# A change to a kernel

A Trainium2 kernel in Tile. Each change is traced through the code before it is run; then its result is given, and at the end why.

## The inputs

From the reference program:

~~~python
D_MODEL = 1024
BATCH = 1
SEQ = 2048
DEPTH = 1
DEC_BATCH = 1
DEC_SEQ = 64
PAST_LEN = 2048
CHUNK = 64
HEAD_DIM = 64
SSM_WIDTH = D_MODEL // 2
SSM_HEADS = SSM_WIDTH // HEAD_DIM
SSM_GROUPS = 2
D_STATE = 128
CONV_W = 4
CONV_DIM = SSM_WIDTH + 2 * SSM_GROUPS * D_STATE
ATTN_WIDTH = D_MODEL - SSM_WIDTH
ATTN_HEADS = ATTN_WIDTH // HEAD_DIM
KV_HEADS = 2
Q_PER_KV = ATTN_HEADS // KV_HEADS
WINDOW = 128
WIN_CHUNKS = WINDOW // CHUNK
D_FF = 256 * math.ceil(8 * D_MODEL / (3 * 256))
IN_COLS = SSM_WIDTH + CONV_DIM + SSM_HEADS + ATTN_WIDTH + 2 * KV_HEADS * HEAD_DIM
V_COL_START = IN_COLS - KV_HEADS * HEAD_DIM
LN_EPS = 1e-5
RMS_EPS = 1e-5
DEEPNORM_ALPHA = (2.0 * DEPTH) ** 0.25
DEEPNORM_BETA = (8.0 * DEPTH) ** -0.25
kernel_name = 'hymba_ssd_swa_sink_alibi_deepnorm_stream_step'
~~~

The reference program's inputs, by name, type and shape:

~~~text
x_prompt: float32 [1, 2048, 1024]
x_sample: float32 [1, 64, 1024]
state_conv: float32 [1, 1, 3, 1024]
state_ssm: float32 [1, 1, 8, 64, 128]
cache_k: float32 [1, 1, 128, 2, 64]
cache_v: float32 [1, 1, 128, 2, 64]
w_in: float32 [1, 1024, 2312]
conv_w: float32 [1, 4, 1024]
conv_b: float32 [1, 1024]
dt_bias: float32 [1, 8]
a_log: float32 [1, 8]
d_skip: float32 [1, 8]
ssm_norm_w: float32 [1, 512]
attn_sinks: float32 [1, 8]
w_out: float32 [1, 1024, 1024]
ln1_g: float32 [1, 1024]
ln1_b: float32 [1, 1024]
w_gate: float32 [1, 1024, 2816]
w_up: float32 [1, 1024, 2816]
w_down: float32 [1, 2816, 1024]
ln2_g: float32 [1, 1024]
ln2_b: float32 [1, 1024]
~~~

## The kernel

This version passes the check below. Parts that the changes do not touch are left out, as marked.

~~~python
import math
from contextlib import ExitStack
from itertools import zip_longest
import concourse.bass as bass
import concourse.tile as tile
from concourse import mybir
from concourse.bass_isa import ReduceOp
from concourse.masks import make_identity
from concourse._compat import with_exitstack
F16 = mybir.dt.float16
BF16 = mybir.dt.bfloat16
F32 = mybir.dt.float32
U32 = mybir.dt.uint32
I32 = mybir.dt.int32
AF = mybir.ActivationFunctionType
ALU = mybir.AluOpType
AX = mybir.AxisListType
PSUM = bass.MemoryType.PSUM
DRAM = bass.MemoryType.DRAM
P = 128
D = 1024
KC = D // P
SEQ = 2048
DSEQ = 64
BLK = 256
NB = SEQ // BLK
DFF = 2816
NF = DFF // P
NP_ = NF // 2
NH = 8
XB = 8
HI = {}
LO = {}
AT = (4,6,7,8)
ALPHA = 2.0 ** 0.25
LN_EPS = 1e-5
RMS_EPS = 1e-5
COL_X, COL_B, COL_C, COL_DT, COL_Q, COL_K = 512, 1024, 1280, 1536, 1544, 2056
VO = 128
DTO = 256
KVW = 264
BK, BV, BQ, BX, BB, BC, BZ = 8, 8, 4, 2, 6, 7, 0
TP = 1.0 / 3.0
@with_exitstack
def layer_kernel(ctx: ExitStack, tc: tile.TileContext, I, O, consts):
    nc = tc.nc
    V, S, G, T, Q = nc.vector, nc.scalar, nc.gpsimd, nc.tensor, nc.sync
    cp = ctx.enter_context(tc.tile_pool(name="cp", bufs=1))
    small = ctx.enter_context(tc.tile_pool(name="small", bufs=4))
    es_w = ExitStack()
    ap_ = es_w.enter_context(tc.tile_pool(name="apool", bufs=9, side="right"))
    dp = ctx.enter_context(tc.tile_pool(name="dp", bufs=1, space=DRAM))
    psm = ctx.enter_context(tc.tile_pool(name="psm", bufs=2, space=PSUM))
    xp = I["x_prompt"].rearrange("b l d -> (b l) d")
    xs = I["x_sample"].rearrange("b l d -> (b l) d")
    def pool(name, stack, **kw):
        return stack.enter_context(tc.tile_pool(name=name, reuse_waits="tile", **kw))
    def bc_ap(ap1d, n):
        return bass.AP(tensor=ap1d.tensor, offset=ap1d.offset, ap=[[0, P], [1, n]])
    def scale_from(amax, inv, s, top=2.0 ** 13, tag="", ps=None):
        pm = small.tile([P, 1], F32, tag="pm" + tag, name="pm")
        if ps is None:
            G.partition_all_reduce(pm, amax, P, ReduceOp.absmax)
        else:
            T.matmul(ps, amax.to_broadcast([P, P]), ident, start=True, stop=True)
            V.tensor_reduce(out=pm, in_=ps, op=ALU.max, axis=AX.X)
        scale_bits(pm, inv, s, top, tag)
    def max3():
        return psx[0].tile([P, P], F32, tag="max", name="pmx")
    psx = []
    def scale_bits(pm, inv, s, top=2.0 ** 13, tag=""):
        pb = small.tile([P, 1], F32, tag="pb" + tag, name="pb")
        V.tensor_scalar(out=pb.bitcast(U32), in0=pm.bitcast(U32), scalar1=0x7F000000, scalar2=0x7F000000,
                        op0=ALU.bitwise_and, op1=ALU.bitwise_xor)
        V.tensor_scalar(out=s, in0=pb, scalar1=2.0 ** 60, scalar2=top, op0=ALU.min, op1=ALU.mult)
        V.reciprocal(inv, s)
    def absmax(out, in_):
        ax = {2: AX.X, 3: AX.XY, 4: AX.XYZ}[len(in_.shape)]
        V.tensor_reduce(out=out, in_=in_, op=ALU.max, axis=ax, apply_absolute_value=True)
    def rsqrt(v, y, n, L=P, tag="rsw"):
        w = small.tile([P, 4], F32, tag=tag, name="rsw")[:L, :n]
        V.tensor_scalar(out=y.bitcast(I32), in0=v.bitcast(I32), scalar1=1, scalar2=None,
                        op0=ALU.arith_shift_right)
        V.tensor_scalar(out=y.bitcast(I32), in0=y.bitcast(I32), scalar1=-1, scalar2=0x5F3759DF,
                        op0=ALU.mult, op1=ALU.add)
        for _ in range(3):
            V.tensor_tensor(out=w, in0=y, in1=y, op=ALU.mult)
            V.scalar_tensor_tensor(out=w, in0=w, scalar=-0.5, in1=v, op0=ALU.mult, op1=ALU.mult)
            V.scalar_tensor_tensor(out=y, in0=w, scalar=1.5, in1=y, op0=ALU.add, op1=ALU.mult)
    def rsqrt1(v, eps, y, L=P):
        w = small.tile([P, 1], F32, tag="rsw1", name="rsw1")[:L]
        V.tensor_scalar(out=v, in0=v, scalar1=eps, scalar2=0.5, op0=ALU.add, op1=ALU.mult)
        V.tensor_scalar(out=y.bitcast(I32), in0=v.bitcast(I32), scalar1=1, scalar2=None,
                        op0=ALU.arith_shift_right)
        V.tensor_scalar(out=y.bitcast(I32), in0=y.bitcast(I32), scalar1=-1, scalar2=0x5EF759DF - 2 ** 31,
                        op0=ALU.mult, op1=ALU.add)
        for _ in range(3):
            V.scalar_tensor_tensor(out=w, in0=y, scalar=v, in1=y, op0=ALU.mult, op1=ALU.mult)
            V.scalar_tensor_tensor(out=y, in0=w, scalar=-1.5, in1=y, op0=ALU.add, op1=ALU.mult)
    def mm3(out, lh, ll, rh, rl, start=True, stop=True, resume=False):
        kw = {"skip_group_check": True} if resume else {}
        T.matmul(out, lh, rh, start=start, stop=False, **kw)
        T.matmul(out, lh, rl, start=False, stop=False, **kw)
        T.matmul(out, ll, rh, start=False, stop=stop, **kw)
    es_a, es_e = ExitStack(), ExitStack()
    ea = pool("ea", es_a, bufs=1, side="right")
    def load_x(src, r0, n, b):
        L = min(n, P)
        ts_ = []
        for t in range((n + P - 1) // P):
            if n < P:
                xt = [ea.tile([P, 512], F32, tag="tmp", bufs=4, name=f"x{b}_{t}_{kk}") for kk in range(2)]
                for kk in range(2):
                    Q.dma_start(out=xt[kk][:L], in_=src[r0:r0 + L, kk * 512:kk * 512 + 512])
            else:
                x_ = ea.tile([P, D], F32, tag="x", bufs=2, name=f"x{b}_{t}")
# ... lines 117 to 120 left out
    def scale_x(ts_, n, ps=None):
        L = min(n, P)
        am = small.tile([P, 2], F32, tag="xam", name="xam")
# ... lines 124 to 130 left out
        am1 = small.tile([P, 1], F32, tag="am", name="am1")
        V.tensor_tensor(out=am1, in0=am[:, 0:1], in1=am[:, 1:2], op=ALU.max)
        xinv = small.tile([P, 2], F32, tag="xinv", name="xinv")
        scale_from(am1, xinv[:, 0:1], xinv[:, 1:2], tag="x", ps=ps)
        return ts_, xinv
    def split_x(ts_, xinv, n, b, parts=False, ps=None):
        L = min(n, P)
        w = min(n, BLK)
        xs_ = [[ea.tile([P, 4, w], F16, tag=f"xh{w}", bufs=XB if w == BLK else 4, name=f"x{b}_{hl}_{kk}")
                for kk in range(2)] for hl in range(2)]
        def part(t, kk):
                xt = ts_[t]
                pt = (ps or psm).tile([P, 4, P], F32, tag="sm" if ps else "mm", name="ptx")
                for k in range(4):
                    T.transpose(pt[:, k, :L], xt[kk][:L, k * P:k * P + P], ident[:L, :L])
                h = xs_[0][kk][:, :, t * P:t * P + L]
                lo = xs_[1][kk][:, :, t * P:t * P + L]
                S.activation(h, pt[:, :, :L], AF.Identity, scale=xinv[:, 1:2])
                V.scalar_tensor_tensor(out=lo, in0=pt[:, :, :L], scalar=xinv[:, 1:2], in1=h,
                                       op0=ALU.mult, op1=ALU.subtract)
# ... lines 151 to 158 left out
    def fetch_w(i, rawp):
        raw = rawp.tile([P, KC, KVW], F32, tag="raw", name=f"raw{i}")
# ... lines 161 to 181 left out
    ident = cp.tile([P, P], F32, name="ident")
    make_identity(nc, ident)
    invw = cp.tile([P, 9], F32, name="invw")
    wsc = cp.tile([P, 9], F32, name="wsc")
    ones = cp.tile([P, 1], F32, name="ones")
    G.memset(ones, 1.0)
    nd = [dp.tile([P, 2, D], F32, name=f"nd{b}", tag=f"nd{b}") for b in range(NB + 1)]
    hd = [[dp.tile([P, 2, 4, P], F16, name=f"hd{b}_{i}", tag=f"hd{b}_{i}") for i in range(8)] for b in range(NB)]
    hds = dp.tile([P, 2, 2, 4, DSEQ], F16, name="hds", tag="hds")
    wsd = [[[dp.tile([P, 2, 4, P], F16, name=f"ws{p}_{m}_{i}", tag=f"ws{p}_{m}_{i}") for i in range(8)]
            for m in range(2)] for p in range(NP_)]
    mix = [dp.tile([P, 2, 2, 2, 4, P] if b < NB else [P, 2, 1, 2, 4, DSEQ], F16, name=f"mix{b}", tag=f"mix{b}")
# ... lines 194 to 198 left out
    def load_w(i, raw):
        w = 256 if i < 8 else KVW
        am = small.tile([P, 1], F32, tag="am", name="am")
        wt = ap_.tile([P, 2, KC, KVW], F16, tag="A", name=f"w{i}")
# ... lines 203 to 219 left out
    ixs = [cp.tile([P, 9], F32, name=f"ix{i}") for i in range(2)]
    xh0 = [split_x(*x_first[0], DSEQ, NB, ps=pss)]
    def first_w(i, raw):
        wA[i] = load_w(i, raw)
        if i == 8:
            xh0.append(split_x(*x_first[1], BLK, 0, ps=pss))
        for j in range(2):
            V.tensor_tensor(out=ixs[j][:, i:i + 1], in0=invw[:, i:i + 1], in1=x_first[j][1][:, 0:1], op=ALU.mult)
    first_w(8, raw8)
    first_w(6, raw6)
    vc = e1.tile([P, P], F32, tag="v", bufs=5, name="vc")
    Q.dma_start(out=vc, in_=I["cache_v"].rearrange("o b t g d -> (o b t) (g d)"))
    vmc = small.tile([P, 1], F32, tag="vmx", bufs=8, name="vmc")
    absmax(vmc, vc)
    ss = ea.tile([P, 4, P], F32, tag="tmp", bufs=4, name="ss")
    Q.dma_start(out=ss, in_=I["state_ssm"].rearrange("o b (j h) p n -> (o b h p) j n", h=2))
    first_w(7, fetch_w(7, rawp))
    triu = e1.tile([P, P], F32, name="triu")
    Q.dma_start(out=triu, in_=consts["triu"])
    abias = e1.tile([P, 4, 192], F32, name="abias")
    sel = cp.tile([P, NH], BF16, name="sel")
# ... lines 241 to 244 left out
    par = cp.tile([P, 84], F32, name="par")
    dts_b = cp.tile([P, NH], F32, name="dtb")
    a_neg = cp.tile([P, NH], F32, name="a_neg")
    dcol = cp.tile([P, 4], F32, name="dcol")
    sink = cp.tile([P, 4], F32, name="sink")
    invm = cp.tile([P, 9], F32, name="invm")
    hsc = cp.tile([P, 2], F32, name="hsc")
    eps = cp.tile([P, 1], F32, name="eps")
    G.memset(eps, 1.0)
    CW = lambda i, c: par[:, i * 8 + c:i * 8 + c + 1]
    CB = lambda c: par[:, 32 + c:33 + c]
    NW = lambda c: par[:, 40 + c:41 + c]
    G1 = par[:, 44:52]
    B1 = par[:, 52:60]
    with tc.tile_pool(name="ld", bufs=1) as ld:
        rows = ld.tile([P, P], F32, name="rows")
# ... lines 261 to 266 left out
        pp = psc.tile([P, P], F32, tag="at", name="pp")
# ... lines 268 to 270 left out
        hv = ld.tile([P, 4, NH], F32, name="hv")
# ... lines 272 to 281 left out
        gm = ld.tile([P, 2], F32, name="gm")
        absmax(gm[:, 0:1], G1)
        absmax(gm[:, 1:2], B1)
        gm2 = ld.tile([P, 2], F32, name="gm2")
        G.partition_all_reduce(gm2, gm, P, ReduceOp.absmax)
        hb = ld.tile([P, 1], F32, name="hb")
# ... lines 288 to 292 left out
    if True:
        def proj_pair(i, xh, n, cols=(0, 1)):
            w = wA[i]
            ps = psm.tile([P, 2, 256], F32, tag="mm", name=f"mm{i}")
            for c in cols:
                for k in range(KC):
                    mm3(ps[:, c, :n], w[:, 0, k, c * P:c * P + P], w[:, 1, k, c * P:c * P + P],
                        xh(0, k, 0, n), xh(1, k, 0, n), start=(k == 0), stop=(k == KC - 1))
            return ps
        def softplus_da(dtr, n, dt, dA):
            sh = [P, 2, NH]
            na = small.tile(sh, F32, tag="sp1", name="na")[:, :n]
            V.scalar_tensor_tensor(out=na, in0=dtr, scalar=-1.0, in1=dtr, op0=ALU.mult, op1=ALU.min)
            u = small.tile(sh, F32, tag="sp2", name="u")[:, :n]
            S.activation(u, na, AF.Exp)
            r = small.tile(sh, F32, tag="sp3", name="r")[:, :n]
            V.tensor_scalar(out=r, in0=u, scalar1=2.0, scalar2=None, op0=ALU.add)
            V.reciprocal(r, r)
            s_ = small.tile(sh, F32, tag="sp4", name="s_")[:, :n]
            V.tensor_tensor(out=s_, in0=u, in1=r, op=ALU.mult)
            t = small.tile(sh, F32, tag="sp5", name="t")[:, :n]
            V.tensor_tensor(out=t, in0=s_, in1=s_, op=ALU.mult)
            q = small.tile(sh, F32, tag="sp6", name="q")[:, :n]
# ... lines 316 to 321 left out
        def in_proj(b, st, xh, ixw):
            sample = b == NB
            n = DSEQ if sample else BLK
            L = min(n, P)
# ... lines 326 to 329 left out
            kT = e1.tile([P, P + BLK], F32, tag="kT", bufs=2, name=f"kT{b}")
            if not sample and b > 0:
                G.tensor_copy(kT[:, :P], st["prev"]["kT"][:, BLK:BLK + P])
            if sample:
                kc_ = e1.tile([P, P], F32, tag="v", bufs=5, name="kc_")
                Q.dma_start(out=kc_[:, :P], in_=I["cache_k"].rearrange("o b t g d -> (o b t) (g d)"))
                pk = psc.tile([P, 512], F32, tag="at", name="pk")
# ... lines 337 to 339 left out
            psv = psm.tile([P, 512], F32, tag="mm", name="psv").rearrange("p (t c) -> p t c", t=2)
# ... lines 341 to 344 left out
            dtr = small.tile([P, 2, NH], F32, tag="dtr", name="dtr")
            for t in range(nt):
# ... lines 347 to 350 left out
                v = e1.tile([P, P], F32, tag="v", bufs=5, name=f"v{b}_{t}")
# ... lines 352 to 355 left out
                vmx = small.tile([P, 1], F32, tag="vmx", bufs=8, name="vmx")
# ... lines 357 to 360 left out
            dt = small.tile([P, 2, NH], F32, tag="dt", name="dt")
            dA = small.tile([P, 2, NH], F32, tag="dA", name="dA")
# ... lines 363 to 366 left out
            bm_ = small.tile([P, 1], F32, tag="bm", name="bm")
# ... lines 368 to 371 left out
            msc = small.tile([P, 1], F32, tag="msc", name="msc")
            if sample or b == 0:
                scale_from(bm_, invm[:, b:b + 1], msc, tag="m")
            xT = e1.tile([P, 4, BLK], F32, tag="xT", bufs=2, name=f"xT{b}")
            bcT = e1.tile([P, 4, BLK], F32, tag="bcT", bufs=2, name=f"bcT{b}")
            hist = small.tile([P, 3, 8], F32, tag="hist", bufs=3, name=f"hist{b}")
            for i, (wi, dst, c2) in enumerate(((6, bcT, 0), (7, bcT, 2), (2, xT, 0), (3, xT, 2))):
# ... lines 379 to 381 left out
                cin = ea.tile([P, 2, BLK + 3], F32, tag="cin", bufs=4, name=f"cin{b}_{i}")
# ... lines 383 to 385 left out
                cc = ea.tile([P, 2, BLK], F32, tag="tmp", bufs=4, name="cc")[:, :, :n]
# ... lines 387 to 391 left out
                th = ea.tile([P, 2, BLK], F32, tag="tmp", bufs=4, name="th")[:, :, :n]
# ... lines 393 to 395 left out
            zs = e1.tile([P, 4, BLK], F32, tag="zs", bufs=2, name=f"zs{b}")
            for i in range(2):
                yield
                ps = proj_pair(i, xh, n)
                zt = ea.tile([P, 2, BLK], F32, tag="tmp", bufs=4, name="zt")[:, :, :n]
                th = ea.tile([P, 2, BLK], F32, tag="tmp", bufs=4, name="zth")[:, :, :n]
# ... lines 402 to 406 left out
            for i in range(2):
                yield
                ps = proj_pair(4 + i, xh, n)
                q = e1.tile([P, 4, 2, 64], F32, tag="q", bufs=4, name=f"q{b}_{i}")
# ... lines 411 to 415 left out
        def mixers(st, Sst):
            b, n = st["b"], st["n"]
            L, nt = st["L"], st["nt"]
            for t in range(nt):
                my = eb.tile([P, 2, 4, L], F16, tag="my", bufs=4, name=f"my{b}_{t}")
                late = (st["bm"], b) if t == 0 and not st["sample"] and b else None
                Sst = ssd_tile(t, L, st["xT"], st["bcT"], st["zs"], st["dt"], st["dA"], Sst, my, st["msc"], late)
                Q.dma_start(out=mix[b][:, 0, t], in_=my)
            for t in range(nt):
                mo = eb.tile([P, 2, 4, L], F16, tag="mo", bufs=3, name=f"mo{b}_{t}")
# ... lines 426 to 429 left out
        def softplus_da_L(dtr, dt, dA, L):
            G.memset(dtr[:, 1], 0.0)
            G.memset(dtr[64:, 0], 0.0)
            softplus_da(dtr, 2, dt, dA)
        def ssd_tile(t, L, xT, bcT, zs, dt, dA, Sst, my, msc, late):
            tok = slice(t * P, t * P + L)
            dAt, dtt = dA[:L, t], dt[:L, t]
            pB = pss.tile([P, 512], F32, tag="sm", name="pB")
# ... lines 438 to 440 left out
            d3 = eb.tile([P, P], F32, tag="d3", bufs=1, name="d3")
# ... lines 442 to 445 left out
            c3 = eb.tile([P, P], BF16, tag="c3", bufs=1, name="c3")[:, :L]
# ... lines 447 to 450 left out
            cs = small.tile([P, NH], F32, tag="cs", name="cs")
            V.tensor_copy(cs[:L], pB[:L, 256:264])
            btok = eb.tile([P, 256], F32, tag="bt", bufs=1, name="btok")
            S.activation(btok[:L], pB[:L, :256], AF.Copy)
            te = small.tile([P, 2, NH], F32, tag="te", name="te")
            if L < P:
                G.memset(te[:, 0], 0.0)
            ex = eb.tile([P, 4, P], F32, tag="ex", bufs=1, name="ex")
            pcb = pss.tile([P, 2, 256], F32, tag="sm", name="pcb")
# ... lines 460 to 463 left out
            cbm = eb.tile([P, 2, P], F32, tag="cbm", bufs=1, name="cbm")
# ... lines 465 to 467 left out
            for g in range(2):
                cum = pss.tile([P, 4, P], F32, tag="sm", name="cum")
# ... lines 470 to 475 left out
                seg = eb.tile([P, 4, P], F32, tag="seg", bufs=3, name="seg")
# ... lines 477 to 489 left out
            px = pss.tile([P, 512], F32, tag="sm", name="px")
            for j in range(4):
                T.transpose(px[:L, j * P:j * P + P], xT[:, j, tok], ident)
            xdt = eb.tile([P, NH, 64], F32, tag="xdt", bufs=1, name="xdt")
            V.tensor_tensor(out=xdt[:L], in0=px[:L].rearrange("p (h d) -> p h d", d=64),
                            in1=dtt.unsqueeze(2).to_broadcast([L, NH, 64]), op=ALU.mult)
            xw = eb.tile([P, NH, 64], F32, tag="xw", bufs=1, name="xw")
            G.tensor_tensor(out=xw[:L], in0=xdt[:L], in1=te[:L, 0].unsqueeze(2).to_broadcast([L, NH, 64]),
                            op=ALU.mult)
            po = pss.tile([P, 4, P], F32, tag="sm", name="po")
            for j in range(4):
                T.matmul(po[:, j, :L], Sst[:, j * P:j * P + P], bcT[:, 2 + j // 2, tok], start=True, stop=True)
            y = eb.tile([P, 4, P], F32, tag="tmpb", bufs=4, name="y")
            V.tensor_tensor(out=y[:, :, :L], in0=po[:, :, :L], in1=ex[:, :, :L], op=ALU.mult)
            pd = pss.tile([P, 4, P], F32, tag="sm", name="pd")
# ... lines 505 to 511 left out
            pS = pss.tile([P, 512], F32, tag="sm", name="pS")
# ... lines 513 to 515 left out
            Sn = e1.tile([P, 512], F32, tag="S", bufs=2, name="Sn")
# ... lines 517 to 520 left out
            sq = eb.tile([P, 4, P], F32, tag="tmpb", bufs=4, name="sq")
            S.activation(sq[:, :, :L], y[:, :, :L], AF.Square)
            pn = pss.tile([P, 512], F32, tag="sm", name="pn")
# ... lines 524 to 527 left out
            vv = small.tile([P, 2], F32, tag="vv", name="vv")
            V.tensor_scalar(out=vv[:L], in0=pn[:L, 256:258], scalar1=1.0 / 256.0, scalar2=RMS_EPS,
                            op0=ALU.mult, op1=ALU.add)
            rs = small.tile([P, 2], F32, tag="rs", name="rs")
            rsqrt(vv[:L], rs[:L], 2, L)
            V.tensor_scalar(out=rs[:L], in0=rs[:L], scalar1=msc[:L], scalar2=None, op0=ALU.mult)
            pr = pss.tile([P, 2, P], F32, tag="sm", name="pr")
            for g in range(2):
                T.matmul(pr[:, g, :L], rs[:L, g:g + 1].to_broadcast([L, P]), ident[:L, :L], start=True, stop=True)
            ms = eb.tile([P, 4, P], F32, tag="tmpb", bufs=4, name="ms")
            for g in range(2):
# ... lines 539 to 543 left out
        def attn_chunk(b, ci, sample, qT, kT, vt, mo, msc):
            first = b == 0 and not sample
            nk = 192 if not first else min(192, 64 * ci + 64)
            k0 = 64 * ci + 192 - nk
            if first and ci < 2:
                segs = [(vt[1], 0, nk, 0)]
            elif ci % 2 == 0:
# ... lines 551 to 553 left out
            pv = [psc.tile([P, 2, 256], F32, tag="at", name="pscr") for g in range(2)]
# ... lines 555 to 558 left out
            scp = eb.tile([P, 832], F32, tag="sc", bufs=2, name="sc")
            sc = scp[:, 64:].rearrange("p (i k) -> p i k", i=4)
            if len(segs) == 2 and segs[0][1]:
                G.memset(scp[:, :64], 0.0)
            m = small.tile([P, 4], F32, tag="m", name="m")
# ... lines 564 to 568 left out
            nm = small.tile([P, 4], F32, tag="nm", name="nm")
            V.tensor_scalar(out=nm, in0=m, scalar1=-1.0, scalar2=None, op0=ALU.mult)
            es = small.tile([P, 4], F32, tag="es", name="es")
# ... lines 572 to 574 left out
            dn = small.tile([P, 4], F32, tag="dn", name="dn")
# ... lines 576 to 581 left out
            PT = []
            for s_, (v, r0, r1, c0) in enumerate(segs):
                ptp = psc.tile([P, 4, P], F32, tag="at", name="ptp")
                PT.append(eb.tile([P, 4, P], F32, tag="PT", bufs=3, name="PT"))
# ... lines 586 to 589 left out
            pov = psc.tile([P, 4, 64], F32, tag="at", name="pov")
# ... lines 591 to 598 left out
        def finish(st, co, so, ko, vo, sample):
            n, L = st["n"], st["L"]
            ph = pss.tile([P, 512], F32, tag="sm", name="ph")
            T.transpose(ph[:24, :P], st["hist"].rearrange("p i c -> p (i c)"), ident)
            ot = eb.tile([P, 512], F32, tag="tmpb", bufs=4, name="ot")
            V.tensor_copy(ot[:24, :P], ph[:24, :P])
            Q.dma_start(out=co.rearrange("o b i (c p) -> (o b i c) p", p=P), in_=ot[:24, :P])
            pS = pss.tile([P, 512], F32, tag="sm", name="pSo")
            for j in range(4):
                T.transpose(pS[:, j * P:j * P + P], st["S"][:, j * P:j * P + P], ident)
            ot2 = eb.tile([P, 4, P], F32, tag="tmpb", bufs=4, name="ot2")
# ... lines 610 to 613 left out
            pk = pss.tile([P, 512], F32, tag="sm", name="pko")
            T.transpose(pk[:, :P], st["kT"][:, n:n + P], ident)
            ot3 = eb.tile([P, 512], F32, tag="tmpb", bufs=4, name="ot3")
# ... lines 617 to 624 left out
    zh = cp.tile([P, 3, 8], F32, name="zh")
    G.memset(zh, 0.0)
    vm0 = small.tile([P, 1], F32, tag="vmx", bufs=8, name="vm0")
    G.memset(vm0, 0.0)
    hs = par[:, 60:84].rearrange("p (i c) -> p i c", i=3)
    pS0 = psc.tile([P, 512], F32, tag="at", name="pS0")
    for j in range(4):
        T.transpose(pS0[:, j * P:j * P + P], ss[:, j], ident)
    S1 = e1.tile([P, 512], F32, tag="S", bufs=2, name="S1")
# ... lines 634 to 637 left out
    def ahead(b):
        if len(nxt) == 1:
            ts_, xinv = scale_x(nxt[0], BLK, pss.tile([P, P], F32, tag="sm", name="pxm") if b > 1 else None)
            nxt[:] = (xinv,) + split_x(ts_, xinv, BLK, b, parts=True)
# ... lines 642 to 650 left out
    S0 = e1.tile([P, 512], F32, tag="S", bufs=2, name="S0")
    G.memset(S0, 0.0)
    mixers(st, S0)
    woi = cp.tile([P, 2], F32, name="woi")
    wos = cp.tile([P, 4], F32, name="wos")
    wo = []
    def prep_wo():
        raws = []
        am8 = small.tile([P, KC], F32, tag="am8", name="am8")
        wov = I["w_out"].rearrange("o e d -> (o e) d")
        for k2 in range(4):
            raw = ap_.tile([P, 2, D], F32, tag="A", name=f"wor{k2}")
            for i in range(2):
# ... lines 664 to 670 left out
                junk = eb.tile([P, D], F16, tag="tmpb", bufs=4, name="junk")
# ... lines 672 to 674 left out
        am = small.tile([P, 1], F32, tag="am", name="amo")
        absmax(am, am8)
        scale_from(am, woi[:, 0:1], woi[:, 1:2], ps=pss.tile([P, P], F32, tag="sm", name="pwm"))
        V.tensor_scalar(out=wos, in0=par[:, 40:44], scalar1=woi[:, 1:2], scalar2=None, op0=ALU.mult)
        V.tensor_scalar(out=woi[:, 0:1], in0=woi[:, 0:1], scalar1=1.0 / ALPHA, scalar2=None, op0=ALU.mult)
        for k in range(KC):
            if k % 2 == 0:
                wt = ap_.tile([P, 2, 2, D], F16, tag="A", name=f"wo{k}")
# ... lines 683 to 696 left out
    for b in range(1, NB):
        xinv, xh, _ = nxt
        nxt = []
        ixw = small.tile([P, 9], F32, tag="ixw", name="ixw")
# ... lines 701 to 703 left out
        for i, _ in enumerate(in_proj(b, st, xh, ixw)):
            if b + 1 < NB and i == 1:
                nxt.append(load_x(xp, (b + 1) * BLK, BLK, b + 1))
            if b + 1 < NB and i in AT:
                ahead(b + 1)
                nxt[2]()
        del st["prev"]
        if b == NB - 1:
            gb1 = ap_.tile([P, 2, D], F32, tag="A", name="gb1")
# ... lines 713 to 718 left out
    def layer_norm(r, L, eps_, mu_r):
        bs = small.tile([P, 2, 6], F32, tag="bs", name="bs")
        for c in range(2):
            V.bn_stats(out=bs[:L, c], in_=r[:, c * 512:c * 512 + 512])
        ag = small.tile([P, 2], F32, tag="ag", name="ag")
        V.bn_aggr(out=ag[:L], in_=bs[:L])
        V.tensor_scalar(out=ag[:L, 1:2], in0=ag[:L, 1:2], scalar1=eps_, scalar2=None, op0=ALU.add)
        V.tensor_copy(mu_r[:L, 0:1], ag[:L, 0:1])
        rsqrt(ag[:L, 1:2], mu_r[:L, 1:2], 1, L, "rsw2")
    es_2 = ExitStack()
    p2 = pool("p2", es_2, bufs=1, side="right")
    gs_ = cp.tile([P, KC], F32, name="gs_")
    bs_ = cp.tile([P, KC], F32, name="bs_")
    V.tensor_scalar(out=gs_, in0=G1, scalar1=hsc[:, 1:2], scalar2=None, op0=ALU.mult)
    V.tensor_scalar(out=bs_, in0=B1, scalar1=hsc[:, 1:2], scalar2=None, op0=ALU.mult)
    def op_rows(b, t, iv):
        L = P if b < NB else DSEQ
        mt = [p2.tile([P, 2, 4, L], F16, tag="mt", bufs=5, name=f"mt{b}_{t}") for kk in range(2)]
        for kk in range(2):
            Q.dma_start(out=mt[kk], in_=mix[b][:, kk, t])
        r = p2.tile([P, D], F32, tag="x", bufs=4, name="x2")[:L]
        Q.dma_start(out=r, in_=(xp[b * BLK + t * P:b * BLK + t * P + L] if b < NB else xs))
        for hh in range(2):
            cs = slice(hh * 512, hh * 512 + 512)
            ps = psm.tile([P, 512], F32, tag="mm", name="pso")
# ... lines 744 to 748 left out
        mr = small.tile([P, 2], F32, tag="mr", name="mr")
        layer_norm(r, L, LN_EPS / ALPHA ** 2, mr)
        V.tensor_scalar(out=r, in0=r, scalar1=mr[:L, 0:1], scalar2=mr[:L, 1:2],
                        op0=ALU.subtract, op1=ALU.mult)
        return r
    hbs, B0, direct = {}, {}, set()
    def op_cols(b, t, r, trp, trt):
        L = P if b < NB else DSEQ
        hb = hbs.setdefault(b, {})
        for kk in range(2):
            pt = trp.tile([P, 4, P], F32, tag=trt, name="pth")
            for k in range(4):
                T.transpose(pt[:, k, :L], r[:, (4 * kk + k) * P:(4 * kk + k + 1) * P], ident[:L, :L])
            h = p2.tile([P, 4, P], F32, tag="hs", bufs=4, name="hs32")
# ... lines 763 to 770 left out
        def put(out, x, i=None):
            here = b < 4 and i in B0
            ht = B0[i][:, b] if here else p2.tile([P, 2, 4, L], F16, tag="ht", bufs=3, name=f"ht{b}")
            S.activation(ht[:, 0], x, AF.Copy)
            V.tensor_tensor(out=ht[:, 1], in0=x, in1=ht[:, 0], op=ALU.subtract)
            if here:
                direct.add((b, i))
            else:
                Q.dma_start(out=out, in_=ht)
# ... lines 780 to 795 left out
    def out_proj(blocks, trp, trt, todo=None):
        for b in blocks:
            iv = small.tile([P, 1], F32, tag="iv", name="iv")
            V.tensor_tensor(out=iv, in0=invm[:, b:b + 1], in1=woi[:, 0:1], op=ALU.mult)
            for t in range(2 if b < NB else 1):
                r = op_rows(b, t, iv)
                if todo:
                    op_cols(*todo)
                todo = (b, t, r, trp, trt)
        return todo
    EARLY = (0, 1)
# ... lines 807 to 812 left out
    ORD = (1, 6, 2, 7, 5, 4, 3)
    def b_tiles(pool_, h, order):
        return {i: pool_.tile([P, 4, 2, 4, P], F16, tag="B", bufs=len(order), name=f"B{h}_{i}") for i in order}
# ... lines 816 to 823 left out
    invs = cp.tile([P, NP_, 3], F32, name="invs")
    wts = {}
    def w_tiles(p, m, order):
        return {i: p3.tile([P, 2, 4, P], F16, tag=f"w{m}", bufs=10, name=f"w{m}_{p}_{i}") for i in order}
    def bound(raw, junk):
        am = small.tile([P, 2], F32, tag="am2", name="am2")
        for j in range(2):
            S.activation(junk, raw[:, j], AF.Abs, accum_out=am[:, j:j + 1])
        V.tensor_tensor(out=am[:, 0:1], in0=am[:, 0:1], in1=am[:, 1:2], op=ALU.max)
        return am[:, 0:1]
    def prep_w(p, m):
        raw = p3.tile([P, KC, 256], F32, tag="raw", bufs=2, name=f"raw{m}_{p}")
# ... lines 836 to 838 left out
        sc = small.tile([P, 1], F32, tag="fsc", name="fsc")
# ... lines 840 to 844 left out
        def put(i, x):
            S.activation(w[i][:, 0], x, AF.Identity, scale=sc)
            V.scalar_tensor_tensor(out=w[i][:, 1], in0=x, scalar=sc, in1=w[i][:, 0], op0=ALU.mult, op1=ALU.subtract)
            Q.dma_start(out=wsd[p][m][i], in_=w[i])
# ... lines 849 to 861 left out
    def prep_d(h, p):
        raw = p3.tile([P, 2, D], F32, tag="raw", bufs=2, name=f"rawd_{p}")
        Q.dma_start(out=raw, in_=wdv[:, p])
        w = {i: p3r.tile([P, 2, 512], F16, tag="wd", bufs=9, name=f"wd_{p}_{i}")
             for i in ((0,) + ORD if scheme(h, p) else (1, 0, 2, 3))}
        am = bound(raw, w[0].rearrange("p l d -> p (l d)"))
        sc = small.tile([P, 1], F32, tag="fsc", name="fsc")
# ... lines 869 to 872 left out
        def put(i, x):
            S.activation(w[i][:, 0], x, AF.Identity, scale=sc)
            V.scalar_tensor_tensor(out=w[i][:, 1], in0=x, scalar=sc, in1=w[i][:, 0], op0=ALU.mult, op1=ALU.subtract)
# ... lines 876 to 888 left out
    def scheme(h, p):
        return h == 1 and p < NP_ - 2
    def load_ws(p, m, order):
        wts[p, m] = w_tiles(p, m, order)
        for i in order:
            Q.dma_start(out=wts[p, m][i], in_=wsd[p][m][i])
    def get_w(h, p, m):
        if p >= NP_:
            h, p = h + 1, 0
        if h == 2:
            return
        if m == 2:
            prep_d(h, p)
        elif h == 0:
            prep_w(p, m)
        else:
            load_ws(p, m, ORD + (0,))
    sB = p3.tile([P, 2, 2, 4, DSEQ], F16, name="sB")
    Q.dma_start(out=sB, in_=hds)
    gb = {}
    def tmp():
        return p3r.tile([P, 512], F32, tag="a", bufs=10, name="a")
    class Group:
        def __init__(self, B, rows):
            self.B, self.rows, self.acts, self.h = B, rows, {}, rows[0][0][0] // 4
            self.sub = B is sB
            self.q0, self.nq = rows[0][0][0] % 4, len(rows)
            self.qs = slice(self.q0, self.q0 + self.nq)
    ACC = {1: ("a", True), 6: ("b", True), 2: ("a", False), 7: ("c", True), 5: ("d", True), 4: ("c", False),
           3: ("d", False)}
    def products_sample(w):
        ps = psp.tile([P, 2, DSEQ], F32, tag="p", name="pss")
        for f in range(2):
            for kk in range(2):
                a = w[((1, 2), (0, 4))[f][kk]]
                for k in range(4):
                    mm3(ps[:, f], a[:, 0, k], a[:, 1, k], sB[:, kk, 0, k], sB[:, kk, 1, k],
                        start=(kk + k == 0), stop=(kk == 1 and k == 3))
        return ps
    def products(w, g):
        s, B = {}, g.B
        tile4 = lambda x: x.rearrange("p (b c) -> p b c", b=4)[:, :g.nq]
        for i in ORD:
            bk, first = ACC[i]
            if first:
                s[bk] = psp.tile([P, 4, P], F32, tag="p", name="ps")[:, :g.nq]
            ps = s[bk]
            for k in range(4):
                mm3(ps, w[i][:, 0, k], w[i][:, 1, k], B[i][:, g.qs, 0, k], B[i][:, g.qs, 1, k],
                    start=first and k == 0, stop=k == 3, resume=not first)
            if i == 1:
                s["u"] = tile4(tmp())
                S.activation(s["u"], ps, AF.Copy)
            elif i == 6:
                V.tensor_tensor(out=s["u"], in0=ps, in1=s["u"], op=ALU.add)
            elif i == 7:
                s["7"] = tile4(tmp())
                S.activation(s["7"], ps, AF.Copy)
            elif i == 5:
                s["5"] = tile4(tmp())
                S.activation(s["5"], ps, AF.Copy)
                G.tensor_tensor(out=s["7"], in0=s["7"], in1=s["5"], op=ALU.add)
            elif i == 4:
                s["21"] = tile4(tmp())
                V.tensor_tensor(out=s["21"], in0=ps, in1=s["u"], op=ALU.add)
            elif i == 3:
                s["12"] = tile4(tmp())
                V.tensor_tensor(out=s["12"], in0=ps, in1=s["u"], op=ALU.add)
                V.tensor_tensor(out=s["7"], in0=s["7"], in1=s["u"], op=ALU.add)
                s["22"], s["11"] = s["7"], s["a"]
        return s
    CS = ("11", "12", "21", "22")
    def gate(p, groups):
        ig = invs[:, p, 0:1]
        for g in groups:
            if g.sub:
                ps = products_sample(wts[p, 0])
                g.sg = p3r.tile([P, 2, DSEQ], F32, tag="sgs", bufs=2, name="sgs")
                S.activation(g.sg, ps, AF.Silu, scale=ig)
                continue
            s = products(wts[p, 0], g)
            g.sg = {}
            for c in CS:
                o = s["5"] if c == "11" else s[c]
                S.activation(o, s[c], AF.Silu, scale=ig)
                g.sg[c] = o
    def up(h, p, groups):
        iu = invs[:, p, 1:2]
        for g in groups:
            am = small.tile([P, 4], F32, tag="ama", name="ama")
            if g.sub:
                o = g.sg
                V.scalar_tensor_tensor(out=o, in0=products_sample(wts[p, 1]), scalar=iu, in1=o,
                                       op0=ALU.mult, op1=ALU.mult)
                absmax(am[:, 0:1], o)
            else:
                s = products(wts[p, 1], g)
                for j, c in enumerate(CS):
                    o = s["5"] if c == "11" else s[c]
                    V.scalar_tensor_tensor(out=o, in0=s[c], scalar=iu, in1=g.sg[c], op0=ALU.mult, op1=ALU.mult)
                    absmax(am[:, j:j + 1], o)
                    s[c] = o
                absmax(am[:, 0:1], am)
            asc = small.tile([P, 1], F32, tag="asc", name="asc")
            ai = small.tile([P, 1], F32, tag="ai", bufs=8, name="ai")
            scale_from(am[:, 0:1], ai, asc, 2.0 ** 11 if scheme(h, p) and not g.sub else 2.0 ** 13,
                       ps=max3())
            act = {}
            g.acts[p] = act, ai
            def split(at, x):
                S.activation(at[:, 0], x, AF.Identity, scale=asc)
                V.scalar_tensor_tensor(out=at[:, 1], in0=x, scalar=asc, in1=at[:, 0], op0=ALU.mult, op1=ALU.subtract)
            def put(i, x):
                if g.nq == 4:
                    act[i] = p3r.tile([P, 2, 4, P], F16, tag="act", bufs=7, name="act")
                else:
                    if i % 2:
                        two[0] = p3r.tile([P, 2, 2, 2, P], F16, tag="act", bufs=7, name="act2")
                    act[i] = two[0][:, (i - 1) % 2]
                split(act[i], x)
            two = [None]
            if g.sub:
                at = p3r.tile([P, 2, 2, DSEQ], F16, tag="acts", bufs=2, name="acts")
                split(at, o)
                for f in range(2):
                    act[f] = at[:, :, f]
                continue
            a11, a12, a21, a22 = s["11"], s["21"], s["12"], s["22"]
            put(1, a11)
            if not scheme(h, p):
                put(2, a12)
                put(3, a21)
                put(4, a22)
                continue
            put(4, a22)
            G.tensor_tensor(out=a22, in0=a21, in1=a22, op=ALU.add)
            G.tensor_tensor(out=a21, in0=a11, in1=a21, op=ALU.subtract)
            G.tensor_tensor(out=a11, in0=a22, in1=a11, op=ALU.subtract)
            put(6, a11)
            put(2, a12)
            put(7, a21)
            put(5, a22)
            G.tensor_tensor(out=a12, in0=a12, in1=a11, op=ALU.subtract)
            put(3, a12)
    accs = {}
    def acc_init(b, t):
        L = P if b < NB else DSEQ
        if b < NB:
            a = accs[b, t] = p3r.tile([P, D], F32, tag="acc", bufs=8, name=f"acc{b}_{t}")
        else:
            a = accs[b, t] = p3.tile([P, 2, D], F32, tag="raw", bufs=2, name="accn")[:, 0]
        Q.dma_start(out=a[:L], in_=nd[b][:L, t])
    def norms2():
        gb[2] = p3.tile([P, 2, D], F32, tag="raw", bufs=2, name="gb")
        for j, nm in enumerate(("ln2_g", "ln2_b")):
            Q.dma_start(out=gb[2][:, j], in_=bc_ap(I[nm], D))
    def add_to(acc, cs, ps, ai):
        V.scalar_tensor_tensor(out=acc[:, cs], in0=ps, scalar=ai, in1=acc[:, cs], op0=ALU.mult, op1=ALU.add)
    HALF = (slice(0, 512), slice(512, 1024))
    def down_sample(p, g):
        (act, aw), wd = g.acts[p], wts[p, 2]
        pd = psm.tile([P, KC, DSEQ], F32, tag="mm", name="pdt")
        for c in range(KC):
            cs = slice(c % 4 * P, c % 4 * P + P)
            for f in range(2):
                w = wd[((1, 0), (2, 3))[f][c // 4]]
                mm3(pd[:, c], w[:, 0, cs], w[:, 1, cs], act[f][:, 0], act[f][:, 1], start=(f == 0), stop=(f == 1))
        if p == 0:
            accs["s"] = p3r.tile([P, KC, DSEQ], F32, name="accs")
            V.tensor_scalar(out=accs["s"], in0=pd, scalar1=aw, scalar2=None, op0=ALU.mult)
        else:
            V.scalar_tensor_tensor(out=accs["s"], in0=pd, scalar=aw, in1=accs["s"], op0=ALU.mult, op1=ALU.add)
        if p == NP_ - 1:
            acc_init(NB, 0)
            r = accs[NB, 0][:DSEQ]
            for hh in range(2):
                pt = psm.tile([P, 512], F32, tag="mm", name="pst")
                for c in range(4):
                    T.transpose(pt[:DSEQ, c * P:c * P + P], accs["s"][:, 4 * hh + c], ident)
                V.tensor_tensor(out=r[:, HALF[hh]], in0=pt[:DSEQ], in1=r[:, HALF[hh]], op=ALU.add)
    def down_rows(p, g, row, end=False):
        (act, aw), wd = g.acts[p], wts[p, 2]
        b, t = row
        for hh in range(2):
            pd = (psp.tile([P, 512], F32, tag="p", name="pds") if end else
                  psm.tile([P, 512], F32, tag="mm", name="pds"))
            for f in range(2):
                w = wd[((1, 0), (2, 3))[f][hh]]
                a = act[1 + f + 2 * t][:, :, b % 4 - g.q0]
                mm3(pd, a[:, 0], a[:, 1], w[:, 0], w[:, 1], start=(f == 0), stop=(f == 1))
            add_to(accs[row], HALF[hh], pd, aw)
    DORD = (1, 2, 7, 5, 6, 4, 3)
    DACC = {1: ("a", True), 6: ("a", False), 2: ("b", True), 7: ("c", True), 5: ("d", True), 4: ("c", False),
            3: ("d", False)}
    def down(p, g, b):
        (act, ai), wd = g.acts[p], wts[p, 2]
        r1, r2 = accs[b, 0], accs[b, 1]
        c1, c2 = HALF
        if p == 0:
            accs[b, "u"] = p3r.tile([P, 512], F32, tag="accu", bufs=4, name=f"accu{b}")
        u = accs[b, "u"]
        bank = {}
        for i in DORD:
            bk, first = DACC[i]
            if first:
                bank[bk] = (psm.tile([P, 512], F32, tag="mm", name="pd") if bk in "ab" else
                            psp.tile([P, 512], F32, tag="p", name="pd"))
            ps = bank[bk]
            mm3(ps, act[i][:, 0, b % 4], act[i][:, 1, b % 4], wd[i][:, 0], wd[i][:, 1], start=first, stop=True,
                resume=not first)
            if i == 6 and p == 0:
                S.activation(u, ps, AF.Identity, scale=ai)
            elif i == 6:
                add_to(u, slice(0, 512), ps, ai)
            else:
                r, cs = {1: (r1, c1), 2: (r1, c1), 7: (r2, c2), 5: (r2, c2), 4: (r2, c1), 3: (r1, c2)}[i]
                add_to(r, cs, ps, ai)
        if not scheme(g.h, p + 1):
            for r, cs in ((r1, c2), (r2, c1), (r2, c2)):
                G.tensor_tensor(out=r[:, cs], in0=r[:, cs], in1=u, op=ALU.add)
    def row_stats(r, L, mu, var):
        junk = p3r.tile([P, 2, 512], F16, tag="wd", bufs=9, name="junk").rearrange("p l d -> p (l d)")[:L]
        sm = small.tile([P, 2], F32, tag="sm", bufs=2, name="sm")
        S.activation(junk, r, AF.Identity, accum_out=sm[:L, 0:1])
        V.tensor_scalar(out=mu, in0=sm[:L, 0:1], scalar1=1.0 / D, scalar2=None, op0=ALU.mult)
        V.tensor_scalar(out=sm[:L, 0:1], in0=sm[:L, 0:1], scalar1=-1.0 / D, scalar2=None, op0=ALU.mult)
        S.activation(junk, r, AF.Square, bias=sm[:L, 0:1], accum_out=sm[:L, 1:2])
        V.tensor_scalar(out=var, in0=sm[:L, 1:2], scalar1=1.0 / D, scalar2=None, op0=ALU.mult)
    def last(rows, end):
        b, n = rows[0][0], len(rows)
        L = P if b < NB else DSEQ
        mv = small.tile([P, 2, 2], F32, tag="mv", bufs=2, name="mv")[:L]
        rs = small.tile([P, 2], F32, tag="mr", name="rs2")[:L, :n]
        nb = small.tile([P, 2], F32, tag="nb", name="nb")[:L, :n]
        with tc.high_priority(offset=PRI):
            for j, row in enumerate(rows):
                r = accs[row][:L]
                if end and j == 0 and b != 7:
                    row_stats(r, L, mv[:, 0, 0:1], mv[:, 0, 1:2])
                else:
                    bs = small.tile([P, 2, 6], F32, tag="bs", name="bs")
                    for c in range(2):
                        V.bn_stats(out=bs[:L, c], in_=r[:, c * 512:c * 512 + 512])
                    V.bn_aggr(out=mv[:, j], in_=bs[:L])
            for j in range(n):
                rsqrt1(mv[:, j, 1:2], LN_EPS / ALPHA ** 2, rs[:, j:j + 1], L)
                if not end:
                    V.scalar_tensor_tensor(out=nb[:, j:j + 1], in0=mv[:, j, 0:1], scalar=-1.0, in1=rs[:, j:j + 1],
                                           op0=ALU.mult, op1=ALU.mult)
        for j, row in enumerate(rows):
            r = accs[row][:L]
            if end:
                V.scalar_tensor_tensor(out=r, in0=r, scalar=mv[:, j, 0:1], in1=gb[2][:L, 0],
                                       op0=ALU.subtract, op1=ALU.mult)
                V.scalar_tensor_tensor(out=r, in0=r, scalar=rs[:, j:j + 1], in1=gb[2][:L, 1],
                                       op0=ALU.mult, op1=ALU.add)
            else:
                S.activation(r, r, AF.Identity, scale=rs[:, j:j + 1], bias=nb[:, j:j + 1])
                V.tensor_tensor(out=r, in0=r, in1=gb[2][:L, 0], op=ALU.mult)
                G.tensor_tensor(out=r, in0=r, in1=gb[2][:L, 1], op=ALU.add)
            c0 = b * BLK + j * P
            Q.dma_start(out=(O["y_p"].rearrange("b l d -> (b l) d")[c0:c0 + P] if b < NB else
                             O["y_s"].rearrange("b l d -> (b l) d")), in_=r)
    PRI = 400
    def prod(q, g, rows):
        if rows is g.rows[0]:
            ai = g.acts[q][1]
            V.tensor_tensor(out=ai, in0=ai, in1=invs[:, q, 2:3], op=ALU.mult)
        if g.sub:
            down_sample(q, g)
            return
        if q == 0:
            for row in rows:
                acc_init(*row)
        if scheme(g.h, q):
            down(q, g, rows[0][0])
            return
        for row in rows:
            down_rows(q, g, row, g.nq < 4)
    def flush(pend):
        if not pend:
            return
        p, groups = pend
        if p == NP_ - 1:
            norms2()
        for g in reversed(groups):
            for rows in g.rows:
                prod(p, g, rows)
                if p == NP_ - 1:
                    last(rows, False)
    for m in range(3):
        get_w(0, 0, m)
    pend = None
    blocks = lambda b0, b1: [[(b, 0), (b, 1)] for b in range(b0, b1)]
    for h in range(2):
        Bt = {**(b_tiles(p3, h, ORD[:5]) if h else B0), **b_tiles(p3r, h, ORD[5:])}
        for i in ORD:
            for q in range(4):
                if h or (q, i) not in direct:
                    Q.dma_start(out=Bt[i][:, q], in_=hd[4 * h + q][i])
        groups = [Group(Bt, blocks(4 * h, 4 * h + 4))]
        if h == 1:
            groups.append(Group(sB, [[(NB, 0)]]))
        for p in range(NP_ - 2 if h else NP_):
            gate(p, groups)
            flush(pend)
            get_w(h, p + 1, 0)
            if p or h:
                get_w(h, p, 2)
            up(h, p, groups)
            get_w(h, p + 1, 1)
            pend = (p, groups)
    p, p1 = NP_ - 2, NP_ - 1
    ga, gs, gb_ = Group(Bt, blocks(4, 6)), groups[1], Group(Bt, blocks(6, 8))
    gate(p, [ga, gs])
    flush(pend)
    get_w(1, p1, 0)
    get_w(1, p, 2)
    up(1, p, [ga, gs])
    get_w(1, p1, 1)
    gate(p1, [ga, gs])
    load_ws(p, 0, ORD)
    get_w(1, p1, 2)
    up(1, p1, [ga, gs])
    load_ws(p, 1, ORD)
    gate(p, [gb_])
    norms2()
    for g in (gs, ga):
        for rows in g.rows:
            prod(p, g, rows)
            prod(p1, g, rows)
    load_ws(p1, 0, ORD)
    up(1, p, [gb_])
    load_ws(p1, 1, ORD)
    for g in (gs, ga):
        for rows in g.rows:
            last(rows, True)
    gate(p1, [gb_])
    for rows in gb_.rows:
        prod(p, gb_, rows)
    up(1, p1, [gb_])
    for rows in gb_.rows:
        prod(p1, gb_, rows)
        last(rows, True)
_INS = ['x_prompt', 'x_sample', 'state_conv', 'state_ssm', 'cache_k', 'cache_v', 'w_in', 'conv_w', 'conv_b',
        'dt_bias', 'a_log', 'd_skip', 'ssm_norm_w', 'attn_sinks', 'w_out', 'ln1_g', 'ln1_b', 'w_gate', 'w_up',
        'w_down', 'ln2_g', 'ln2_b']
_OUTS = [('y_p', (1, 2048, 1024)), ('y_s', (1, 64, 1024)), ('conv_p', (1, 1, 3, 1024)),
         ('ssm_p', (1, 1, 8, 64, 128)), ('k_p', (1, 1, 128, 2, 64)), ('v_p', (1, 1, 128, 2, 64)),
         ('conv_s', (1, 1, 3, 1024)), ('ssm_s', (1, 1, 8, 64, 128)), ('k_s', (1, 1, 128, 2, 64)),
         ('v_s', (1, 1, 128, 2, 64))]
def _constants():
    import numpy as np
    triu = np.triu(np.ones((P, P), np.float32))
    q = np.arange(64)[:, None] + 128
    dist = np.abs(q - np.arange(192)[None, :]).astype(np.float32)
    abias = np.zeros((P, 4, 192), np.float32)
    for jj in range(2):
        for g in range(2):
            for hp in range(2):
                abias[64 * jj:64 * jj + 64, 2 * g + hp] = -(2.0 ** -(4 * g + 2 * hp + jj + 1)) * dist
    return {"triu": triu, "abias": abias}
def build(shapes):
    import numpy as _np
    import concourse.bacc as _bacc
    nc = _bacc.Bacc("TRN2", target_bir_lowering=False, num_devices=1, dynamic_dma_scratch_size=1024)
    I = {k: nc.dram_tensor(f"in_{k}", shapes[k], F32, kind="ExternalInput").ap() for k in _INS}
    C = {k: nc.dram_tensor(f"c_{k}", v.shape, F32, kind="ExternalInput").ap() for k, v in _constants().items()}
    O = {k: nc.dram_tensor(f"out_{k}", s, F32, kind="ExternalOutput").ap() for k, s in _OUTS}
    with tile.TileContext(nc, schedule_with_timeline_sim=True) as tc:
        layer_kernel(tc, I, O, C)
    return nc
def kernel(**inputs):
    import numpy as _np
    from concourse.bass_utils import run_bass_kernel_spmd as _run
    arrays = {f"in_{k}": _np.ascontiguousarray(inputs[k]) for k in _INS}
    arrays.update({f"c_{k}": v for k, v in _constants().items()})
    nc = build({k: inputs[k].shape for k in _INS})
    r = _run(nc, [arrays], core_ids=[0])
    return tuple(r.results[0][f"out_{k}"] for k, _ in _OUTS)
~~~

## The check

Each version is built for the chip and then run in the instruction-level simulator with its race detector on. The run must end, and the outputs must be finite and agree with the reference within bounds. A version can fail by a data race, a semaphore race, a deadlock, NaN or inf, wrong values, a read of memory that it has not written, or a refusal by the build. The simulator fills memory that was never written with NaN and refuses most reads of bytes that still belong to an earlier tile. Tile gives a tile its slot at its first write; tiles of one tag take their slots in the order in which the code first writes them, while other ready work may be reordered; a deadlock over slots is found when the kernel is built. The race detector takes semaphore waits and drains, with what follows from them, as order. Queue order serves between TensorE's matmuls and transposes, except in the row-tile case below; on another engine it does not order a compute instruction's write after an earlier compute instruction's read, whatever the distance. It also counts as data races, when nothing orders them, two engines on one PSUM bank and 32-partition quadrant, reads included; two matmuls from different row tiles of one tiling mode into one bank and quadrant; and two Pool instructions in which different Q7 cores both read or both write the same 16 partitions, the cores being counted from each operand's start partition. A wait on an engine's compute instruction covers its earlier compute instructions. Most reads of SBUF or PSUM bytes last written under another tensor's name are refused, padding included.

## Change 1, to the kernel above

~~~diff
--- before.py
+++ after.py
@@ -1123,7 +1123,7 @@
         with tc.high_priority(offset=PRI):
             for j, row in enumerate(rows):
                 r = accs[row][:L]
-                if end and j == 0 and b != 7:
+                if end and (b == 6 or j == 0 and b != 7):
                     row_stats(r, L, mv[:, 0, 0:1], mv[:, 0, 1:2])
                 else:
                     bs = small.tile([P, 2, 6], F32, tag="bs", name="bs")
@@ -1224,9 +1224,9 @@
         for rows in g.rows:
             last(rows, True)
     gate(p1, [gb_])
+    up(1, p1, [gb_])
     for rows in gb_.rows:
         prod(p, gb_, rows)
-    up(1, p1, [gb_])
     for rows in gb_.rows:
         prod(p1, gb_, rows)
         last(rows, True)
~~~

### Trace

1. Hunk 1, in `last`: the test that picks `row_stats` over `bn_stats` becomes `end and (b == 6 or j == 0 and b != 7)`. It touches tags "mv", "sm", "bs" and the junk tile of tag "wd". Hunk 2, in the tail: `up(1, p1, [gb_])` moves ahead of the `prod(p, gb_, rows)` loop. It touches tags "act", "a", "ama", "asc", "ai", "acts", the psp tag "p" and the max bank.

2. Hunk 1, truth table. `and` binds tighter than `or`, so the test reads end and (b == 6, or (j == 0 and b != 7)). `rows[0][0]` gives b. The `end=True` calls come from `for g in (gs, ga)`, with b = 8, 4, 5, and from `gb_.rows`, with b = 6, 7. For b = 8, 4 and 5, j = 0 takes `row_stats`, as before; for b = 4 and 5, j = 1 takes `bn_aggr(out=mv[:, j])`. For b = 7 both rows take bn. For b = 6, j = 0 is unchanged, while j = 1 moves from `bn_aggr` to `row_stats`.

3. Which bytes does that new call write? The line is `row_stats(r, L, mv[:, 0, 0:1], mv[:, 0, 1:2])`, with a literal 0 in place of j. In `row_stats` the writes are `out=mu` and `out=var`, hence mv[:,0,0] and mv[:,0,1]. At b = 6, j = 0 these columns receive the statistics of row (6,0). At j = 1 they are overwritten by those of row (6,1). The only statement that ever filled mv[:,1,:] was `V.bn_aggr(out=mv[:, j], ...)` with j = 1, and it no longer runs for b = 6.

4. Does anything read mv[:,1,:] for b = 6? n = 2, since `blocks(6, 8)` gives [(6,0),(6,1)]. The loop `for j in range(n): rsqrt1(mv[:, j, 1:2], ...)` at j = 1 begins with `V.tensor_scalar(out=v, in0=v, scalar1=eps, ...)`, which reads mv[:,1,1] as in0. Later, `scalar=mv[:, j, 0:1]` with j = 1 reads mv[:,1,0]. No write in this tile precedes either read.

5. What lies in those bytes? `mv` is a fresh `small.tile([P, 2, 2], F32, tag="mv", bufs=2)` for every call of `last`. Many earlier calls (the `last(rows, False)` ones for b = 0..3, then b = 8, 4, 5) have used the two slots, so the bytes were last written under an earlier mv tile. The sample tile only covers 64 partitions and one j, but older tiles filled the rest. The simulator refuses most reads of bytes that still belong to an earlier tile. Nothing initialises the new tile as a whole. The finding holds on every schedule.

6. Hunk 2, tag "act", bufs=7. With nq = 2 and p = 9 or 10, `scheme(1, p)` is p < 9, hence false, and each `up` makes two tiles (i = 1 and i = 3). Sequence: ga p 2, ga p1 2, gb_ p 2, gb_ p1 2, eight in all. The eighth waits for a ga tile, whose readers are the `prod` calls printed before `up(1, p, [gb_])`. Those do not depend on the moved `up`, so no cycle forms.

7. Tag "a", bufs=10. `gate(p1, [gb_])` leaves four tiles live (5, 12, 21, 7) and frees u after its last reader. The moved `up` takes five, making nine. `down_rows` takes none. The count fits.

8. PSUM tag "p": does a held bank block the order? In `up`, s["a"] is released after the c = "11" step, and the `prod` calls now come later in the code, so their pds tiles queue behind finished readers. Tag "ai" has bufs=8; six tiles (gs, ga and gb_, each for p and p1) are at most live.

9. Weights: `wts[p1, 1]` is set by `load_ws(p1, 1, ORD)` before the moved call. `wts[p, 2]` and `wts[p1, 2]` hold four "wd" slots each, eight of nine, leaving one for junk. At b = 6 two junk tiles follow one another; the first frees after its Square activation, before the second needs it. That is order on one tag without a cycle.

10. Are the values of hunk 2 intact? `g.acts[p]` is keyed by p, so both entries coexist, and `prod(p)` scales `ai` once, on the first rows. The order of additions to the accumulators is unchanged.

11. Weighing: the reorder closes on slot counts. The extended condition leaves mv[:,1,:] unwritten for b = 6 and `rsqrt1` reads it. Row (6,0) would also be normalised by the statistics of row (6,1), a wrong value, but that shows only in the final comparison. The refused read should be met first, during the simulated run.

Verdict before the run: it reads memory that it has not written, or goes out of bounds (chance of passing: 2 in 100).

### Result

The version read memory that it had not written, or went out of bounds.

~~~text
RuntimeError: Attempt to read data for sbuf tensor mv_25470 (id: 2714) accessed memory that's potentially conflicting with
  - mv_25056 (line 1120, id: 2683)
~~~

## Trying a fix

Step 3 names the fault: the literal 0 in `row_stats(r, L, mv[:, 0, 0:1], mv[:, 0, 1:2])`. The reader refused at mv_25470, id 2714, is the b = 6 tile; mv_25056, line 1120 and id 2683, is an earlier `last` call's tile in the same slot. Indexing by j suffices.

~~~diff
--- before.py
+++ after.py
@@ -1125,5 +1125,5 @@
                 r = accs[row][:L]
                 if end and (b == 6 or j == 0 and b != 7):
-                    row_stats(r, L, mv[:, 0, 0:1], mv[:, 0, 1:2])
+                    row_stats(r, L, mv[:, j, 0:1], mv[:, j, 1:2])
                 else:
                     bs = small.tile([P, 2, 6], F32, tag="bs", name="bs")
~~~

With j as index, row (6,1) fills the two columns that `rsqrt1` and the final scaling read, and row (6,0) keeps its own statistics; j = 0 calls are unchanged. The second junk tile follows the first in the ninth "wd" slot, and the two "sm" tiles fit their two slots. What is left is the moved `up`, whose code never ran to the end; that change 1 was built already shows its "act", "a" and PSUM slots free of a cycle. Chance of passing: 91 in 100.

The patched version passed the check.

The run confirms that indexing by j removes the refused read; the outputs also agree within bounds, though the patched version was not run on a chip. The patch cures the fault: row (6,1) now has its own two columns and row (6,0) keeps its statistics. It adds no order beyond what the data need and gives up no part of the change. Both hunks ran together, so neither is proven alone. The text of the try ties the second junk tile to the ninth "wd" slot, and the code does not force that. The last readers of `wts[p, 2]` are printed before `last` is called for b = 6, so its four slots can be free by then too.

## Why change 1 failed

The deciding rule is the check's: most reads of bytes that still belong to an earlier tile are refused, `rsqrt1`'s read of `mv[:, 1, 1]` among them. Before the change, `end and j == 0 and b != 7` let only j = 0 reach the `row_stats` line, where the literal 0 and j agree, and `V.bn_aggr(out=mv[:, j], ...)` served j = 1. The code settles that a chip would be harmed: (6,0) is normalised with the statistics of (6,1), and (6,1) with stale ones, so y_p would be wrong. That outcome was not run.

The trace in hindsight. Steps 3 to 5 decided it. Step 4 is false as worded: "No write in this tile precedes either read". `row_stats` had already written `mv[:, 0, 0]` and `mv[:, 0, 1]`, and `rsqrt1` writes `mv[:, 1, 1]` before the later read of `mv[:, 1, 0]`. The true fact is that `mv[:, 1, 1]` has no write before its first read and `mv[:, 1, 0]` has none at all. Step 1 also lists tag "acts" for the moved call, but `up` allocates that tag only under `if g.sub:`, and `gb_` is not built on `sB`, so the moved call does not touch it; nothing later rests on this. The other counts hold on recount: eight "act" tiles over seven slots, nine of ten "a", six of eight "ai", eight of nine "wd". Step 9 leans on `prep_d`, partly left out. Step 8 gives no count of PSUM slots, and the line that opens `psp` is left out, so the printed code alone does not settle the PSUM order. The second fault of step 11, wrong statistics for (6,0), is gone from the patched version. That version keeps the moved `up`: the doubts of steps 6 to 9, over slots, were settled when change 1 was built, and the pass of the patched version settles that of step 10, over values.

To carry over. When a condition is widened so that a branch serves further loop indices, check that every destination in the branch whose value is read later for each index uses the loop index, and that each column read later still has a writer. Scratch that is used up within one pass needs no index.
